# A change to a kernel

A Trainium2 kernel in raw Bass. Each change is traced through the code before it is run; then its result is given, and at the end why.

## The inputs

From the reference program:

~~~python
D_MODEL = 2048
BATCH = 1
SEQ = 512
DEPTH = 2
DEC_BATCH = 8
DEC_SEQ = 4
PAST_LEN = 4096
PAGE_SIZE = 128
N_MIXERS = 2
N_RWKV = (DEPTH + 1) // 2
N_HGRN = DEPTH // 2
RWKV_HEAD = 64
RWKV_HEADS = D_MODEL // RWKV_HEAD
RWKV_DECAY_LORA = max(32, int(round(1.8 * D_MODEL ** 0.5 / 32)) * 32)
RWKV_AAA_LORA = max(32, int(round(1.8 * D_MODEL ** 0.5 / 32)) * 32)
RWKV_MV_LORA = max(32, int(round(1.3 * D_MODEL ** 0.5 / 32)) * 32)
RWKV_GN_EPS = 1e-5 * RWKV_HEAD
N_SHIFT_MIX = 6
HGRN_EXPAND = 128
HGRN_HEADS = D_MODEL // HGRN_EXPAND
HGRN_DK = HGRN_EXPAND
HGRN_DV = D_MODEL // HGRN_HEADS
HGRN_CHUNK = 64
NORM_EPS = 1e-6
GATE_FLOOR = 1e-30
kernel_name = 'hybrid_rwkv7_hgrn2_decode_step'
_drawn_inputs = setup_inputs
def setup_inputs(seed: int = 0) -> dict:
    key = jax.random.key(seed)
    ks = jax.random.split(key, 32)
    f32 = jnp.float32
    D = D_MODEL
    nrm = lambda kk, shape, s: s * jax.random.normal(kk, shape, f32)
    return {
        'x_prompt': nrm(ks[0], (BATCH, SEQ, D), 1.0),
        'x_sample': nrm(ks[1], (DEC_BATCH, DEC_SEQ, D), 1.0),
        'state_rwkv_shift': nrm(ks[2], (N_RWKV, DEC_BATCH, D), 1.0),
        'state_rwkv_wkv': nrm(ks[3], (N_RWKV, DEC_BATCH, RWKV_HEADS, RWKV_HEAD, RWKV_HEAD), 0.5),
        'state_hgrn': nrm(ks[4], (N_HGRN, DEC_BATCH, HGRN_HEADS, HGRN_DK, HGRN_DV), 0.5),
        'norm_pre': 1.0 + nrm(ks[5], (DEPTH, D), 0.02),
        'norm_post': 1.0 + nrm(ks[6], (DEPTH, D), 0.02),
        'rwkv_mu': jax.random.uniform(ks[7], (N_RWKV, N_SHIFT_MIX, D), f32),
        'rwkv_w_in': nrm(ks[8], (N_RWKV, 4, D, D), D ** -0.5),
        'rwkv_w0': jax.random.uniform(ks[9], (N_RWKV, D), f32, -4.0, 1.0),
        'rwkv_w1': nrm(ks[10], (N_RWKV, D, RWKV_DECAY_LORA), D ** -0.5),
        'rwkv_w2': nrm(ks[11], (N_RWKV, RWKV_DECAY_LORA, D), 0.1 * RWKV_DECAY_LORA ** -0.5),
        'rwkv_a0': nrm(ks[12], (N_RWKV, D), 0.1),
        'rwkv_a1': nrm(ks[13], (N_RWKV, D, RWKV_AAA_LORA), D ** -0.5),
        'rwkv_a2': nrm(ks[14], (N_RWKV, RWKV_AAA_LORA, D), RWKV_AAA_LORA ** -0.5),
        'rwkv_v0': nrm(ks[15], (N_RWKV - 1, D), 0.1),
        'rwkv_v1': nrm(ks[16], (N_RWKV - 1, D, RWKV_MV_LORA), D ** -0.5),
        'rwkv_v2': nrm(ks[17], (N_RWKV - 1, RWKV_MV_LORA, D), RWKV_MV_LORA ** -0.5),
        'rwkv_k_k': 0.85 + nrm(ks[18], (N_RWKV, D), 0.05),
        'rwkv_k_a': 1.0 + nrm(ks[19], (N_RWKV, D), 0.05),
        'rwkv_r_k': nrm(ks[20], (N_RWKV, RWKV_HEADS, RWKV_HEAD), 0.1),
        'rwkv_ln_w': 1.0 + nrm(ks[21], (N_RWKV, D), 0.02),
        'rwkv_ln_b': nrm(ks[22], (N_RWKV, D), 0.01),
        'rwkv_w_o': nrm(ks[23], (N_RWKV, D, D), D ** -0.5),
        'hgrn_w_in': nrm(ks[24], (N_HGRN, D, 4 * D), D ** -0.5),
        'hgrn_lb_logits': nrm(ks[25], (N_HGRN, HGRN_HEADS * HGRN_DK), 0.5),
        'hgrn_norm_w': 1.0 + nrm(ks[26], (N_HGRN, HGRN_DV), 0.02),
        'hgrn_w_o': nrm(ks[27], (N_HGRN, D, D), D ** -0.5),
    }
def setup_inputs(seed=0):
    import zlib
    import numpy as np
    out = dict(_drawn_inputs(seed))
    spreads = {}
    factors = {'norm_post': 2.768,
     'rwkv_w1': 7.069,
     'rwkv_w2': 7.203,
     'rwkv_ln_w': 3.422,
     'rwkv_ln_b': 6.774,
     'hgrn_norm_w': 5.279}
    for name, (base, spread) in spreads.items():
        noise = np.random.default_rng([zlib.crc32(name.encode()), seed]).standard_normal(out[name].shape)
        drawn = base * np.exp(spread * noise) if base else spread * noise
        out[name] = __import__('jax').numpy.asarray(drawn.astype(out[name].dtype))
    for name, factor in factors.items():
        out[name] = (out[name] * factor).astype(out[name].dtype)
    return out
~~~

## The kernel

This version passes the check below. Parts that the changes do not touch are left out, as marked.

~~~python
from collections import namedtuple
from contextlib import ExitStack
import numpy as np
import concourse.bass as bass
from concourse import mybir
ALU = mybir.AluOpType
ACT = mybir.ActivationFunctionType
F32 = mybir.dt.float32
F32R = mybir.dt.float32r
P = 128
D = 2048
KT = D // P
# ... lines 13 to 15 left out
T = SEQ + SMP
# ... lines 17 to 83 left out
def rwkv(nc, keep, d):
    with ExitStack() as ctx:
        R = Region(nc, ctx, "w")
        params, eps = keep.params, keep.eps
        HP = 1 + SEQ + NB * (DS + 1)
        lora, raw, w_hi, w_lo, o = keep.lora, keep.raw, keep.w_hi, keep.w_lo, keep.o
# ... lines 90 to 100 left out
        hn, nxt = area.sb("h", [P, KT, HP]), area.sb("nxt", [P, KT, T])
        x = nxt
        over = Area(nc, "e", area.at)
        mix = [rstd, area.sb("mix1", [P, T])]
# ... lines 105 to 126 left out
        MT, Mak, Mrb, TiT, Ti, X = (early.sb(n, [P, SEQ]) for n in ("MT", "Mak", "Mrb", "TiT", "Ti", "X"))
        Btok, Ktok, Atok, Vtok = (early.sb(n, [P, SEQ]) for n in ("Btok", "Ktok", "Atok", "Vtok"))
        at_b = early.sb("at_b", [P, NB * (C + DS)])
        bds, kds = early.sb("bds", [P, C]), early.sb("kds", [P, C])
        Ms, toks = early.sb("Ms", [P, 4 * C]), early.sb("toks", [P, 3 * C])
        assert early.at <= nc.sbuf_usable_end
        zs = later.sb("zt", [P, T])
        ybuf, yc, ysq, rs = (later.sb(n, [P, T]) for n in ("ybuf", "yc", "ysq", "rs"))
        Mrk, R0, U0, TA, G, S, rhoE = (later.sb(n, [P, SEQ]) for n in ("Mrk", "R0", "U0", "TA", "G", "S", "rhoE"))
        Rs = later.sb("Rs", [P, HD])
        Us = [later.sb(f"Us{b}", [P, HD]) for b in range(2)]
        Um, Vm, Sd = (later.sb(n, [P, NB, HD]) for n in ("Um", "Vm", "Sd"))
        assert later.at <= early_at
        pair = [R.ps(f"pair{b}", [P, 2, 512]) for b in range(4)]
# ... lines 141 to 147 stand in the diff
                   "raw_in0 raw_in1 raw_hi raw_lo tile_ready evac stored0 stored1")
        s = R.sems("const_in r_in k_in0 k_in1 v_in z_in w2w_in w2a_in S0_in zeroed "
                   "ss_mm ksq ssm lnk rn lora_w lora_a sgw sga scan csx Wi We Wp W kf k2 rk bonus_mm bv kkn bb rho "
                   "at bt kt at_b bds kds "
                   "r0ta_mm r0 ta u0_mm u0 g_mm g wh_mm rhoe_mm rhoe chain_mm state y_mm y_ev eyed "
                   "strict_mm MT tit0 ti x_mm X yt_mm tit mak "
                   "incl_mm mrb mrk bk_mm btok ktok av_mm atok vtok "
                   "sm_mm sMs stoks sR_mm sR sMU_mm sU sy_mm sy Vm Um Sd sd_mm snew "
                   "mean_mm ysq yc var_mm lnv rs yn yb yz "
                   "wp_out ws_out o_in o_hi o_lo", "c")
        k_in = [s.k_in0, s.k_in1]
        X_AT = (0, 4, 8, 12, 14, 16)
        x_in = {X_AT[m]: sem for m, sem in enumerate((p.x_in0, p.x_in1, p.x_in2, p.x_in3, p.x_in4))}
        LAG = 6
        raw_in, stored, w1_in = [p.raw_in0, p.raw_in1], [p.stored0, p.stored1], [p.w1_in0, p.w1_in1]
        NPRJ = 4
        NT = NPRJ * KT
        NLORA = 2 * KT
        LORA_AT = {slot: range(4 * (slot - 2), 4 * slot - 4) for slot in range(2, 10)}
# ... lines 167 to 173 left out
        def groups(t, kt=None):
# ... lines 175 to 179 left out
        def rows(hh):
            return slice(HD * hh, HD * hh + HD)
        def q32(g):
            return slice(HC * g, HC * g + HC)
        def cut(t, c):
            return t[:, c * C:(c + 1) * C]
        def by_chunk(t, c0=0):
            return t[:, c0 * C:SEQ].rearrange("p (c t) -> p c t", t=C)
        def each(mask, c0=0):
            return mask[:, :].unsqueeze(1).broadcast_to([P, NCH - c0, C])
        @block.sync
        def _(sp):
            sp.dma_start(ones[:, :], keep.const("ones")).then_inc(p.ones_in, 16)
            for k0, k1 in zip(X_AT, X_AT[1:]):
# ... lines 194 to 202 stand in the diff
                sp.dma_start(rt[:, :], d.rkvz[0][j]).then_inc(s.r_in, 16)
            def load_v(j):
                sp.dma_start(vt[:, :], d.rkvz[2][j]).then_inc(s.v_in, 16)
            def load_w2w(j):
                sp.dma_start(w2[:, 0, :], d.w2[0][j]).then_inc(s.w2w_in, 16)
            def load_w2a(j):
                sp.dma_start(w2[:, 1, :], d.w2[1][j]).then_inc(s.w2a_in, 16)
            def load_state(j):
                sp.dma_start(S0[:, :, :], d.wkv[j]).then_inc(s.S0_in, 16)
            def first_pair(n):
                if n == 51:
                    sp.wait_ge(p.last_ready, 2)
                    sp.dma_start(d.last, last[:, :, :]).then_inc(p.last_out, 16)
                    sp.wait_ge(p.x_hi_ready, NT)
                    sp.wait_ge(p.x_lo_ready, NT)
# ... lines 218 to 227 left out
                elif n == 56:
                    sp.wait_ge(s.lora_w, 1)
                    load_w2w(1)
                elif n == 57:
                    sp.wait_ge(s.lora_a, 1)
                    load_w2a(1)
                elif n == 58:
# ... lines 235 to 238 left out
                elif n == 59:
# ... lines 240 to 242 left out
                elif n == 62:
                    sp.wait_ge(s.lora_w, 2)
                    load_w2w(2)
            for n in range(2, NT):
# ... lines 247 to 250 left out
                sp.dma_start(raw[n % 2][:, :], d.w_in[n]).then_inc(raw_in[n % 2], 16)
                first_pair(n)
                for i in LORA_AT.get(n - 3, ()):
# ... lines 254 to 261 left out
            sp.wait_ge(p.tile_ready, NT)
            for i in range(KT):
# ... lines 264 to 266 left out
                if i == KT - 3:
                    sp.wait_ge(p.raw_hi, NT)
                    sp.wait_ge(p.raw_lo, NT)
                    for b in range(2):
                        sp.dma_start(raw[b][:, :], d.rwkv_wo[b]).then_inc(s.o_in, 16)
# ... lines 272 to 294 left out
                    sp.wait_ge(s.bv, j + 1)
                    sp.wait_ge(s.av_mm, j + 1)
                    sp.wait_ge(s.sm_mm, j + 1)
                    load_v(h)
                if h + 1 < KT:
                    sp.wait_ge(s.lora_w, h + 1)
                    load_w2w(h + 1)
                if i >= 0:
                    sp.wait_ge(s.state, NCH * (i + 1))
                    sp.dma_start(d.wkv_p[i], cut(S, NCH - 1)).then_inc(s.wp_out, 16)
            for sem in (s.wp_out, s.ws_out):
                sp.wait_ge(sem, 16 * KT)
        def level_ps(j):
            return l_ps if j else c1_ps
# ... lines 309 to 319 stand in the diff
                pe.wait_ge(p.lora_mix, 2 * i + 2)
                pe.wait_ge(w1_in[i % 2], 16 * (i // 2 + 1))
                if i == 0:
                    pe.wait_ge(p.rstd_ready, 1)
                for a in range(2):
                    mm = pe.matmul(pair[2 + n][0:LORA, a, 0:TH], w1[i % 2][:, :],
                                   mix[i % 2][:, a * TH:(a + 1) * TH], start=(kt == 0), stop=(kt == KT - 1))
                mm.then_inc(p.lora_used, 1)
            def over_halves(lhsT, rhs):
                for a in range(2):
                    mm = pe.matmul(q[:, a, 0:TH], lhsT, rhs[:, a * TH:(a + 1) * TH], start=True, stop=True)
                return mm
            def quarter(out, o_half, lhsT, rhs, i_half, start=True, stop=True):
                return pe.matmul(out[rows(o_half)], lhsT[rows(i_half)], rhs[rows(i_half)], start=start, stop=stop,
# ... lines 334 to 359 left out
            def rank_a(j):
                pe.wait_ge(s.w2a_in, 16 * (j + 1))
                pe.wait_ge(s.sgw, j + 1)
                over_halves(w2[:, 1, :], lora[1]).then_inc(s.lora_a, 1)
# ... lines 364 to 493 left out
                over_halves(k.center[:, :], ybuf).then_inc(s.mean_mm, 1)
            def variance(i):
                pe.wait_ge(s.ysq, i + 1)
                pe.wait_ge(s.yc, i + 1)
                over_halves(k.bones[:, :], ysq).then_inc(s.var_mm, 1)
            def first_pair(n, kt):
                if (n, kt) == (51, 2):
                    pe.wait_ge(s.const_in, 16)
                    pe.wait_ge(p.lora_out, 2)
                    square_sum(0)
                elif (n, kt) == (51, 9):
                    rank_w(0)
                elif (n, kt) == (52, 8):
                    rank_a(0)
                elif (n, kt) == (53, 12):
                    bonus(0)
                elif (n, kt) == (54, 12):
                    strict(0)
                elif (n, kt) == (55, 5):
                    b_and_k_by_token(0)
                elif (n, kt) == (55, 11):
                    a_and_v_by_token(0)
                elif (n, kt) == (56, 3):
                    inclusive(0)
                elif (n, kt) == (56, 6):
                    square_sum(1)
                elif (n, kt) == (56, 13):
                    rank_w(1)
                elif 57 <= n < 57 + NL and kt == 3:
                    level_x(0, n - 56)
                elif 57 <= n < 57 + NL and kt == 9:
                    level_yt(0, n - 56)
                elif (n, kt) == (63, 4):
                    pe.wait_ge(p.evac, 63)
                    samples(0)
                elif (n, kt) == (63, 11):
                    sample_right(0)
            def first_three(n, kt):
                if kt == 0:
                    pe.wait_ge(p.raw_hi, n + 1)
                    pe.wait_ge(p.raw_lo, n + 1)
                    if n == 2:
                        pe.wait_ge(p.rstd_ready, 1)
                pe.wait_ge(p.x_hi_ready, kt + 1)
                pe.wait_ge(p.x_lo_ready, kt + 1)
                mm = dense_kt(pe, pair[(0, 1, 3)[n]], w_hi[n], w_lo[n], x_hi, x_lo, kt)
                if kt == KT - 1:
                    mm.then_inc(p.tile_ready, 1)
            for kt in range(3):
                first_three(0, kt)
            for kt in range(3):
                first_three(1, kt)
            for kt in range(3, KT):
                first_three(0, kt)
# ... lines 548 to 552 left out
            for n in range(3, NT):
# ... lines 554 to 557 left out
                steps = dict(zip((7, 10, 13, 15), LORA_AT.get(n - 1, ())))
                for kt in range(KT):
                    if n % KT == 0:
                        pe.wait_ge(p.x_hi_ready, n + kt + 1)
                        pe.wait_ge(p.x_lo_ready, n + kt + 1)
                    mm = dense_kt(pe, pair[b], w_hi[b], w_lo[b], x_hi, x_lo, kt)
                    if kt == KT - 1:
                        mm.then_inc(p.tile_ready, 1)
                    elif n % KT == KT - 1 and n != NT - 1:
                        mm.then_inc(p.kt_used, 1)
                    if kt in steps:
                        lora_step(steps[kt])
                    first_pair(n, kt)
            pe.wait_ge(p.evac, NT)
            for i in range(KT):
                j, h = i + 1, i + 2
                back, front, ahead = i >= 0, 0 <= j < KT, h < KT
                if front:
                    rank_a(j)
                if back:
                    sample_step(i, 0)
                    first_right(i)
                    sample_step(i, 1)
                    sample_step(i, 2)
                    g_and_value_y(i)
                    u_and_value_state(i)
                if front:
                    bonus(j)
                if back:
                    rho_rest(i)
                    u_state(i)
                    sample_states(i)
                    chain(i, 1)
                if front:
                    strict(j)
                if back:
                    chain(i, 2)
                if ahead:
# ... lines 596 to 599 left out
                if front:
# ... lines 601 to 607 left out
                if front:
# ... lines 609 to 612 left out
                if front:
# ... lines 614 to 619 left out
                if front:
# ... lines 621 to 624 left out
                if front:
# ... lines 626 to 629 left out
                if front:
# ... lines 631 to 634 left out
                if front:
                    level_x(j, 4)
                    inclusive(j)
                    level_yt(j, 4)
                if ahead:
                    rank_w(h)
                if back:
                    chain(i, 7)
                if front:
                    level_x(j, 5)
                    sample_right(j)
                    level_yt(j, 5)
        @block.scalar
        def _(act):
            for kt in range(0, KT, 2):
# ... lines 650 to 657 stand in the diff
                act.wait_ge(raw_in[n % 2], 16 * (n // 2 + 1))
                if n >= 3:
                    act.wait_ge(p.tile_ready, n - 1)
                act.copy(w_hi[2 if n == 2 else n % 2][:, :], raw[n % 2][:, :]).then_inc(p.raw_hi, 1)
            def own_sequence(dst, kt, n, sem):
                act.activation(dst[:, 0:SEQ], now(hn, kt), ACT.Copy, scale=omu[:, kt, n:n + 1]).then_inc(sem, 1)
            def own_part(dst, kt, n, sem):
                own_sequence(dst, kt, n, sem)
                act.activation(fours(dst[:, SEQ:T]), groups(hn, kt)[:, :, 1:], ACT.Copy, scale=omu[:, kt, n:n + 1]
                               ).then_inc(sem, 1)
            def evacuate(n):
                func = ACT.Silu if n // KT == NPRJ - 1 else ACT.Copy
                act.wait_ge(p.tile_ready, n + 1)
                act.wait_ge(stored[n % 2], 16 * (n // 2))
                act.activation(halves(stage[n % 2][:, :]), pair[3 if n == 2 else n % 2][:, :, 0:TH], func).then_inc(p.evac, 1)
                act.wait_ge(p.evac, n + 1)
                act.dma_start(d.rkvz[n // KT][n % KT], stage[n % 2][:, :]).then_inc(stored[n % 2], 16)
            def gate_w(j):
                act.wait_ge(s.lora_w, j + 1)
                if j:
                    act.wait_ge(s.at, j)
                act.activation(halves(csx[:, :]), q[:, :, 0:TH], ACT.Sigmoid, bias=par(params, "w0", j)).then_inc(s.sgw, 1)
# ... lines 680 to 686 left out
            def key_square(h):
                act.wait_ge(k_in[h % 2], 16 * (h // 2 + 1))
                act.activation(ksq[:, :], kt_[h % 2][:, :], ACT.Square, scale=par(params, "k_k", h)).then_inc(s.ksq, 1)
# ... lines 690 to 715 left out
            def first_pair(n):
                if n == 50:
                    act.wait_ge(p.x_lo_ready, NT)
                    key_square(0)
                elif n == 51:
                    key_root(0)
                elif n == 52:
                    gate_w(0)
                elif n == 53:
                    gate_a(0)
                    decay_before(0)
                elif n == 54:
                    key_square(1)
                    act.wait_ge(s.const_in, 16)
                    decay_after(0)
                elif n == 55:
                    b_and_k_tokens(0)
                    a_and_v_tokens(0)
                elif n == 56:
# ... lines 735 to 762 stand in the diff
                        act.activation(halves(lora[m][:, :]), pair[2 + m][0:LORA, :, 0:TH], func).then_inc(p.lora_out, 1)
                first_pair(n + 1)
                nx = n // KT + 1
                for kt in NEXT_AT.get(n, ()):
                    act.wait_ge(p.x_lo_ready, KT * (nx - 1) + kt + 1)
                    act.wait_ge(p.x_hi_ready, KT * (nx - 1) + kt + 1)
                    own_part(nxt[:, kt, :], kt, nx, p.nxt_u)
                if n % KT == KT - 2 and n != NT - 2:
                    for kt in range(KT):
                        act.wait_ge(p.nxt_ready, 2 * (KT * (nx - 1) + kt + 1))
                        if kt < KT - 1:
                            act.wait_ge(p.kt_used, (KT - 1) * (nx - 1) + kt + 1)
                        else:
                            act.wait_ge(p.tile_ready, n + 2)
                        act.copy(x_hi[:, kt, :], nxt[:, kt, :]).then_inc(p.x_hi_ready, 1)
            act.wait_ge(p.tile_ready, NT)
            for i in range(KT):
                j, h = i + 1, i + 2
                back, front, ahead = i >= 0, 0 <= j < KT, h < KT
                if front:
                    gate_w(j)
                if i == KT - 1:
                    act.wait_ge(s.o_in, 32)
                    for b in range(2):
                        act.copy(w_hi[b][:, :], raw[b][:, :]).then_inc(s.o_hi, 1)
                if back:
                    act.wait_ge(s.sR_mm, i + 1)
                    act.copy(Rs[:, :], cut(m_ps, 0)).then_inc(s.sR, 1)
                if front:
                    gate_a(j)
                if back:
                    act.wait_ge(s.r0ta_mm, i + 1)
                    act.copy(TA[:, C:], c1_ps[:, C:]).then_inc(s.ta, 1)
                    act.copy(R0[:, :], c0_ps[:, :]).then_inc(s.r0, 1)
                if front:
                    decay_before(j)
                if back:
                    act.wait_ge(s.u0_mm, i + 1)
                    act.copy(U0[:, :], c0_ps[:, :]).then_inc(s.u0, 1)
                if ahead:
                    key_square(h)
                if front:
# ... lines 805 to 808 left out
                if ahead:
                    key_root(h)
                if front:
# ... lines 812 to 815 left out
                if front:
                    a_and_v_tokens(j)
                if back:
                    act.wait_ge(s.mean_mm, i + 1)
                    act.activation(halves(ysq[:, :]), q[:, :, 0:TH], ACT.Square).then_inc(s.ysq, 1)
                    if i:
                        act.wait_ge(s.yz, i)
                    act.copy(halves(yc[:, :]), q[:, :, 0:TH]).then_inc(s.yc, 1)
                    act.wait_ge(s.var_mm, i + 1)
                    act.activation(halves(rs[:, :]), q[:, :, 0:TH], ACT.Ln, scale=1.0 / HD, bias=eps[:, 1:2]
                                   ).then_inc(s.lnv, 1)
                if front:
                    sample_tokens(j)
                if back:
                    act.wait_ge(s.lnv, i + 1)
                    act.activation(rs[:, :], rs[:, :], ACT.Exp, scale=-0.5).then_inc(s.rs, 1)
        @block.gpsimd
# ... lines 833 to 839 stand in the diff
            for t in (at_b, bds, kds):
                pool.memset(t[:, :], 0.0).then_inc(s.zeroed, 1)
            pool.wait_ge(s.const_in, 16)
            pool.wait_ge(p.tile_ready, NT)
            seq = k.seq[:, :].unsqueeze(2).broadcast_to([P, NB, HD])
            for i in range(-1, KT):
                j = i + 1
                if i >= 0:
                    pool.wait_ge(s.We, 2 * i + 2)
                    pool.wait_ge(s.S0_in, 16 * (i + 1))
                    if i:
                        pool.wait_ge(s.ws_out, 16 * i)
                    pool.tensor_tensor(Sd[:, :, :], S0[:, :, :],
                                       We[i % 2][:, NCH:].unsqueeze(2).broadcast_to([P, NB, HD]), ALU.mult
                                       ).then_inc(s.Sd, 1)
                    pool.wait_ge(s.stoks, i + 1)
                    pool.tensor_tensor(Vm[:, :, :], cut(toks, 2).unsqueeze(1).broadcast_to([P, NB, HD]), seq, ALU.mult
                                       ).then_inc(s.Vm, 1)
                    pool.wait_ge(s.sU, 3 * i + 3)
                    pool.tensor_tensor(Um[:, :, :], Us[0][:, :].unsqueeze(1).broadcast_to([P, NB, HD]), seq, ALU.mult
                                       ).then_inc(s.Um, 1)
# ... lines 861 to 870 stand in the diff
                dve.wait_ge(p.raw_hi, n + 1)
                if n >= 3:
                    dve.wait_ge(p.tile_ready, n - 1)
                b = 2 if n == 2 else n % 2
                dve.tensor_tensor(w_lo[b][:, :], raw[n % 2][:, :], w_hi[b][:, :].bitcast(F32),
                                  ALU.subtract).then_inc(p.raw_lo, 1)
            def ago_sequence(dst, kt, n, sem):
                dve.scalar_tensor_tensor(dst[:, 0:SEQ], ago(hn, kt), par(params, f"mu{n}", kt), dst[:, 0:SEQ],
                                         ALU.mult, ALU.add).then_inc(sem, 1)
            def add_ago(dst, kt, n, sem):
                mu = par(params, f"mu{n}", kt)
                ago_sequence(dst, kt, n, sem)
                dve.scalar_tensor_tensor(fours(dst[:, SEQ:T]), groups(hn, kt)[:, :, 0:DS], mu, fours(dst[:, SEQ:T]),
                                         ALU.mult, ALU.add).then_inc(sem, 1)
            def low_part(kt):
                dve.tensor_tensor(x_lo[:, kt, :], nxt[:, kt, :], x_hi[:, kt, :].bitcast(F32), ALU.subtract
                                  ).then_inc(p.x_lo_ready, 1)
            def link(i, c):
                dve.wait_ge(s.chain_mm, (NCH - 1) * i + c)
                dve.scalar_tensor_tensor(cut(S, c), cut(c0_ps, c), We[i % 2][:, c:c + 1], cut(S, c), ALU.mult, ALU.add
# ... lines 891 to 894 left out
            def add_tit(j, l):
                dve.wait_ge(s.yt_mm, NL * j + l)
                dve.tensor_tensor(TiT[:, :], level_ps(j)[:, :], TiT[:, :], ALU.add).then_inc(s.tit, 1)
# ... lines 898 to 903 left out
            def sample_u(i, n):
                dve.wait_ge(s.sMU_mm, 3 * i + n + 1)
                dve.tensor_tensor(Us[n % 2][:, :], cut(m_ps, 0), Rs[:, :], ALU.add).then_inc(s.sU, 1)
# ... lines 907 to 914 left out
            def decay_sum(j):
                dve.wait_ge(s.sgw, j + 1)
                dve.tensor_tensor_scan(cs[:, :], k.reset[:, :], csx[:, :], 0.0, ALU.mult, ALU.add).then_inc(s.scan, 1)
# ... lines 918 to 923 left out
            def new_key(j):
                dve.wait_ge(k_in[j % 2], 16 * (j // 2 + 1))
                dve.wait_ge(s.kf, j + 1)
                dve.scalar_tensor_tensor(k2[:, :], k2[:, :], 1.0, kt_[j % 2][:, :], ALU.add, ALU.mult).then_inc(s.k2, 1)
# ... lines 928 to 978 left out
            def first_pair(n):
                if n == 51:
                    dve.wait_ge(p.x_hi_ready, NT)
                    key_floor(0)
                elif n == 52:
# ... lines 984 to 986 left out
                elif n == 53:
# ... lines 988 to 992 left out
                elif n == 54:
                    removal(0)
                    bonus_out(0)
                    dve.wait_ge(s.zeroed, 3)
                    sample_inputs(0)
                    decayed_r(0)
                elif n == 55:
                    first_inverse(0)
                    key_matrix(0)
                elif n == 56:
                    removal_matrix(0)
                    key_floor(1)
                elif 57 <= n < 57 + NL:
                    if n == 57:
                        key_unit(1)
                    mask_x(0, n - 56)
                    if n - 56 < NL:
                        add_tit(0, n - 56)
                        turn_ti(0, n - 56)
                elif n == NT - 1:
                    sample_masks(0)
            dve.wait_ge(p.rstd_ready, 1)
            smp = x[:, :, SEQ:T]
            by_seq = smp.rearrange("p k (b j) -> p k b j", j=DS)
            tmp = stage[0][:, 0:KT * SMP].rearrange("p (k b j) -> p k b j", b=NB, j=DS)
            def every(t, n):
                return t[:, :, n:n + 1].unsqueeze(3).broadcast_to([P, KT, NB, DS])
# ... lines 1020 to 1028 stand in the diff
            own_rows(1)
            dve.wait_ge(p.shifted, 1)
            dve.wait_ge(p.h_smp, 1)
# ... lines 1032 to 1041 stand in the diff
            split_lo(0)
            for kt in range(1, KT + 1):
                if kt < KT:
                    dve.wait_ge(p.h_ready, kt + 1)
                    dve.wait_ge(p.u_ready, kt + 1)
                    ago_sequence(nxt[:, kt, :], kt, 0, p.mix_ready)
                if kt + 1 < KT:
                    own_rows(kt + 1)
                dve.wait_ge(p.x_hi_ready, kt)
                dve.wait_ge(p.mix_ready, kt)
                dve.wait_ge(p.s_mix, 1)
                low_part(kt - 1)
                if kt == 2:
                    split_lo(1)
                elif kt == 6:
# ... lines 1057 to 1068 stand in the diff
                    dve.wait_ge(p.nxt_u, 2 * (KT * (nx - 1) + kt + 1))
                    add_ago(nxt[:, kt, :], kt, nx, p.nxt_ready)
                if n % KT == KT - 2 and n != NT - 2:
                    for kt in range(KT):
                        dve.wait_ge(p.x_hi_ready, KT * nx + kt + 1)
                        dve.wait_ge(p.nxt_ready, 2 * (KT * (nx - 1) + kt + 1))
                        low_part(kt)
            dve.wait_ge(p.tile_ready, NT)
            for i in range(KT):
                j, h = i + 1, i + 2
                back, front, ahead = i >= 0, 0 <= j < KT, h < KT
                if front:
                    decay_sum(j)
                if back:
# ... lines 1083 to 1087 left out
                if front:
# ... lines 1089 to 1091 left out
                if front:
# ... lines 1093 to 1096 left out
                if front:
                    bonus_rows(j)
                if back:
                    dve.wait_ge(s.g_mm, i + 1)
                    dve.tensor_tensor(by_chunk(G, 1), by_chunk(c1_ps, 1), each(k.eye, 1), ALU.add).then_inc(s.g, 1)
                if front:
                    inputs_by_decay(j)
                if back:
                    dve.wait_ge(s.rhoe_mm, i + 1)
                    dve.tensor_tensor(rhoE[:, C:], c1_ps[:, C:], rho[:, C:SEQ], ALU.add).then_inc(s.rhoe, 1)
                if front:
# ... lines 1108 to 1115 left out
                if front:
                    bonus_out(j)
                if back:
                    dve.wait_ge(s.sd_mm, i + 1)
                    dve.wait_ge(s.Sd, i + 1)
                    dve.tensor_tensor(Sd[:, :, :].rearrange("p b v -> p (b v)"), m_ps[:, :],
                                      Sd[:, :, :].rearrange("p b v -> p (b v)"), ALU.add).then_inc(s.snew, 1)
                    link(i, 2)
                if front:
# ... lines 1125 to 1127 left out
                if ahead:
                    key_floor(h)
                if front:
# ... lines 1131 to 1134 left out
                if front:
# ... lines 1136 to 1139 left out
                if front:
# ... lines 1141 to 1143 left out
                if front:
                    add_tit(j, 2)
                    turn_ti(j, 2)
                if ahead:
                    key_unit(h)
                if front:
# ... lines 1150 to 1159 left out
                if i == KT - 1:
                    for b in range(2):
                        dve.wait_ge(s.o_hi, b + 1)
                        dve.tensor_tensor(w_lo[b][:, :], raw[b][:, :], w_hi[b][:, :].bitcast(F32), ALU.subtract
                                          ).then_inc(s.o_lo, 1)
                if back:
# ... lines 1166 to 1171 left out
                    dve.scalar_tensor_tensor(yc[:, :], yc[:, :], par(params, "ln_b", i), bv[i % 2][:, :], ALU.add, ALU.add
                                             ).then_inc(s.yb, 1)
                if front:
                    mask_x(j, 5)
                if back:
                    dve.wait_ge(s.yb, i + 1)
                    dve.wait_ge(s.z_in, 16 * (i + 1))
                    if i == 0:
                        dve.wait_ge(p.last_out, 16)
                        for b in range(2):
                            dve.wait_ge(stored[b], 16 * (NT // 2))
                    dve.tensor_tensor(o[:, i, :], yc[:, :], zs[:, :], ALU.mult).then_inc(s.yz, 1)
def trunk(nc, keep, d):
    with ExitStack() as ctx:
# ... lines 1186 to 1192 left out
        raw, w_hi, w_lo, o = keep.raw, keep.w_hi, keep.w_lo, keep.o
# ... lines 1194 to 1207 left out
        x1_row = rows + [raw[b][:, T * i:T * i + T] for b in range(2) for i in range(3)]
# ... lines 1209 to 1214 left out
        s = R.sems("const_in " + " ".join(f"x_in{n}" for n in range(KT)) + " "
                   "raw_in0 raw_in1 raw_hi raw_lo tile_ready evac hi lo "
                   "sq_ready sq_used acc ss_mm ln rstd scaled t x1 x1_out y y_out "
                   "zeroed lb_a lb_b states_in s_out sn_out "
                   "sig f1 f2 kg qr q1 zs kx qx ex lev_mm lev_ev s_ev a_ev "
                   "vt_mm vtok kt_mm ktok kv_mm S o_mm so_mm o_ev osq os_mm oln ors sd vm sn_mm sn on yz")
        x_in = list(s[1:1 + KT])
        raw_in = [s.raw_in0, s.raw_in1]
        H0, H1 = KT, 5 * KT
        NT = 6 * KT
# ... lines 1225 to 1239 left out
        def _(sp):
            def weights(g):
# ... lines 1242 to 1244 left out
                sp.dma_start(raw[g % 2][:, :], weight_tile(g)).then_inc(raw_in[g % 2], 16)
# ... lines 1246 to 1254 left out
            for kt in range(NR):
                sp.dma_start(x_row[kt], d.xT[kt]).then_inc(x_in[kt], 16)
            for g in range(4, H0 + 3):
                weights(g)
            for kt in range(NR, KT):
                sp.wait_ge(s.x1, kt - NR + 1)
                sp.dma_start(x_row[kt], d.xT[kt]).then_inc(x_in[kt], 16)
# ... lines 1262 to 1285 left out
            for kt in range(NR):
                sp.dma_start(x1_row[kt], d.x1[kt]).then_inc(x_in[kt], 16)
            for g in range(H1 + 4, NT):
                weights(g)
            sp.wait_ge(s.raw_hi, NT - 2)
            sp.wait_ge(s.raw_lo, NT - 2)
            for kt in range(NR, KT):
                sp.dma_start(x1_row[kt], d.x1[kt]).then_inc(x_in[kt], 16)
# ... lines 1294 to 1299 left out
        def _(pe):
            def begin(g):
# ... lines 1302 to 1307 left out
                elif g >= H1 + 2:
# ... lines 1309 to 1314 left out
            def dense(g, steps):
                begin(g)
                for kt in range(KT):
                    part(g, kt)
                    if kt in steps:
                        steps[kt]()
            def two_dense(g, first_x, steps):
                for n in range(KT + LAG):
# ... lines 1323 to 1331 left out
                    if n in steps:
                        steps[n]()
# ... lines 1334 to 1345 left out
            def next_sums(n):
# ... lines 1347 to 1350 left out
                mm.then_inc(s.ss_mm if n == KT - 1 else s.sq_used, 1)
            def level(e, n):
# ... lines 1353 to 1356 left out
                elif n == 1:
# ... lines 1358 to 1365 left out
                elif e:
# ... lines 1367 to 1379 left out
                elif n == 6:
# ... lines 1381 to 1478 left out
            for g in range(H1 + 2, NT - 1):
                dense(g, {})
            dense(NT - 1, {8: lambda: out_sums(2, 2 * KT - 4)})
            out_last(2, KT - 1).then_inc(s.ss_mm, 1)
        @block.scalar
        def _(act):
            def split_hi(g):
                act.wait_ge(raw_in[g % 2], 16 * (g // 2))
                act.wait_ge(s.tile_ready, g - 1)
                act.copy(w_hi[g % 2][:, :], raw[g % 2][:, :]).then_inc(s.raw_hi, 1)
            def square(q, n, src):
                if q == 1:
                    if n >= 2:
                        act.wait_ge(s.sq_used, n - 1)
                elif n >= 3:
# ... lines 1494 to 1497 left out
                act.activation(src if src is dst else (halves(dst[:, :]) if src.shape[1] == 2 else dst[:, :]), src, ACT.Square
# ... lines 1499 to 1524 left out
            for g in range(H0):
# ... lines 1526 to 1528 left out
                split_hi(g + 2)
# ... lines 1530 to 1572 left out
            def out_copy(e):
# ... lines 1574 to 1580 left out
                act.activation(sq[:, :], o[:, e, :], ACT.Square).then_inc(s.osq, 1)
# ... lines 1582 to 1590 left out
            for e in range(KT):
                n = H0 + 4 * e
                if e:
# ... lines 1594 to 1596 left out
                    split_hi(n + 2)
                    act.wait_ge(s.evac, n + 2)
                    silu(qr, s.qr)
                    split_hi(n + 3)
                else:
                    act.wait_ge(s.tile_ready, n + 1)
                    act.copy(halves(F[:, :]), pair[n % 2][:, :, 0:TH]).then_inc(s.evac, 1)
                    split_hi(n + 2)
# ... lines 1605 to 1610 left out
                    split_hi(n + 3)
                split_hi(n + 4)
# ... lines 1613 to 1617 left out
                if e < KT - 1:
                    act.wait_ge(s.evac, n + 4)
                    silu(zs, s.zs)
                    split_hi(n + 5)
# ... lines 1622 to 1624 left out
            split_hi(H1 + 1)
# ... lines 1626 to 1636 left out
            for g in range(H1, NT):
                if g == NT - 1:
                    act.activation(warm[:, :], eps[:, 0:1], ACT.Ln)
                out_tile(2, g, "post1")
                if g + 2 < NT:
                    split_hi(g + 2)
            root(2, rstd)
        @block.gpsimd
        def _(pool):
            for t in (A, Dg, As):
                pool.memset(t[:, :], 0.0).then_inc(s.zeroed, 1)
# ... lines 1648 to 1662 left out
        def _(dve):
            def split_lo(g):
                dve.wait_ge(s.raw_hi, g - 1)
                dve.wait_ge(s.tile_ready, g - 1)
                dve.tensor_tensor(w_lo[g % 2][:, :], raw[g % 2][:, :], w_hi[g % 2][:, :].bitcast(F32),
                                  ALU.subtract).then_inc(s.raw_lo, 1)
            def add_square(q, n):
# ... lines 1670 to 1672 left out
                dve.tensor_tensor(acc[:, :], acc[:, :], squares[n % 2][:, :], ALU.add).then_inc(s.acc, 1)
# ... lines 1674 to 1702 left out
            dve.tensor_scalar(oml[:, :], lb[:, :], -1.0, 1.0, ALU.mult, ALU.add).then_inc(s.lb_a, 1)
            dve.wait_ge(s.lb_a, 5)
            for g in range(H0 - 1):
                if g:
                    add_square(0, g)
                split_lo(g + 2)
            last_tile(0, H0 - 1, "post0")
            split_lo(H0 + 1)
            for kt in range(KT + 1):
# ... lines 1712 to 1715 left out
                if kt < KT:
                    dve.wait_ge(x_in[kt], 16)
                    dve.wait_ge(s.t, kt + 1)
                    dve.tensor_tensor(o[:, kt, :], o[:, kt, :], x_row[kt], ALU.add).then_inc(s.x1, 1)
            dve.wait_ge(s.const_in, 16 * len(names))
            dve.wait_ge(s.zeroed, 3)
            split_lo(H0 + 2)
# ... lines 1723 to 1728 left out
            def gate(e):
                lb_e, oml_e = (t[:, e:e + 1] for t in (lb, oml))
                dve.wait_ge(s.sig, 2 * e + 2)
                dve.tensor_scalar(F[:, :], F[:, :], oml_e, lb_e, ALU.mult, ALU.add).then_inc(s.f1, 1)
# ... lines 1733 to 1742 left out
            def widen(e, l):
# ... lines 1744 to 1756 left out
                elif l == 2:
# ... lines 1758 to 1780 left out
            def chain(e):
# ... lines 1782 to 1787 left out
                for c in range(1, 4):
                    dve.wait_ge(s.S, 4 * e + c)
                    dve.scalar_tensor_tensor(S[c][:, :], S[c - 1][:, :], E[7][:, c:c + 1], blk(tok_ps, c),
                                             ALU.mult, ALU.add).then_inc(s.S, 1)
            def sample_states(e):
                for hb, src in enumerate((lev_ps[1], tok_ps)):
# ... lines 1794 to 1796 left out
                    dve.tensor_tensor(half_s, src[:, :], half_s, ALU.add).then_inc(s.sn, 1)
# ... lines 1798 to 1805 left out
            for e in range(KT):
                n = H0 + 4 * e
                if e:
# ... lines 1809 to 1811 left out
                    split_lo(n + 2)
# ... lines 1813 to 1823 left out
                split_lo(n + 3)
# ... lines 1825 to 1833 left out
                split_lo(n + 4)
# ... lines 1835 to 1838 left out
                if e < KT - 1:
                    chain(e)
                    scaled_out(n + 3, zs)
                    split_lo(n + 5)
# ... lines 1843 to 1846 left out
            split_lo(H1 + 1)
# ... lines 1848 to 1854 left out
            for g in range(H1, NT - 1):
                if g > H1:
                    add_square(2, g - H1)
                if g + 2 < NT:
                    split_lo(g + 2)
            last_tile(2, NT - 1, "post1")
            for kt in range(KT):
                normed(1, kt, H1)
                dve.wait_ge(x_in[kt], 32)
                dve.wait_ge(s.t, KT + kt + 1)
                dve.tensor_tensor(o[:, kt, :], o[:, kt, :], x1_row[kt], ALU.add).then_inc(s.y, 1)
# ... lines 1866 to 1913 left out
def program(nc, d, col):
    with ExitStack() as ctx:
        R = Region(nc, ctx, "keep")
        keep = named(
            params=R.sb("params", [P, KT, NPAR]), eps=R.sb("eps", [P, 4]),
            lora=[R.sb(f"lora{n}", [LORA, T]) for n in range(2)],
            raw_at=nc.sbuf_base, raw=[R.sb(f"raw{b}", [P, D]) for b in range(2)],
# ... lines 1921 to 1926 left out
def kernel(**inputs):
# ... lines 1928 to 1955 left out
    d = named(
# ... lines 1957 to 1964 left out
        w_in=give("w_in", np.concatenate([weight_tiles(g["rwkv_w_in"][0, n]) for n in range(4)])),
# ... lines 1966 to 1987 left out
~~~

## The check

Each version is built for the chip and then run in the instruction-level simulator with its race detector on. The run must end, and the outputs must be finite and agree with the reference within bounds. A version can fail by a data race, a semaphore race, a deadlock, NaN or inf, wrong values, a read of memory that it has not written, or a refusal by the build. The simulator fills memory that was never written with NaN and refuses most reads of bytes that still belong to an earlier tile. The race detector takes semaphore waits and drains, with what follows from them, as order. Queue order serves between TensorE's matmuls and transposes, except in the row-tile case below; on another engine it does not order a compute instruction's write after an earlier compute instruction's read, whatever the distance. It also counts as data races, when nothing orders them, two engines on one PSUM bank and 32-partition quadrant, reads included; two matmuls from different row tiles of one tiling mode into one bank and quadrant; and two Pool instructions in which different Q7 cores both read or both write the same 16 partitions, the cores being counted from each operand's start partition. A wait on an engine's compute instruction covers its earlier compute instructions. Most reads of SBUF or PSUM bytes last written under another tensor's name are refused, padding included.

## Change 1, to the kernel above

~~~diff
--- before.py
+++ after.py
@@ -141,7 +141,7 @@
         q = pair[2]
         l_ps, m_ps, c0_ps, y_ps, c1_ps, f_ps = (pair[b][:, n, :] for b, n in ((0, 0), (0, 1), (1, 0), (1, 1), (3, 0), (3, 1)))
         p = R.sems("ones_in x_in0 x_in1 x_in2 x_in3 x_in4 par_in shift_in omu zeroed w1_in0 w1_in1 "
-                   "sq_even sq_odd sq_used ln_ready rstd_ready hs_scaled h_smp s_own s_ago s_mix "
+                   "sq_even sq_odd sq_pair sq_used ln_ready rstd_ready hs_scaled h_smp s_own s_ago s_mix "
                    "h_ready shifted last_ready last_out "
                    "u_ready mix_ready x_hi_ready x_lo_ready kt_used nxt_u nxt_ready "
                    "lora_u lora_mix lora_used lora_out "
@@ -194,9 +194,9 @@
                 sp.dma_start(x[:, k0:k1, :], d.xT[k0:k1].rearrange("k p c -> p k c")).then_inc(x_in[k0], 16)
             sp.dma_start(eps[:, :], keep.const("eps")).then_inc(p.par_in, 16)
             sp.dma_start(params[:, :, :], d.params).then_inc(p.par_in, 16)
+            sp.dma_start(raw[0][:, :], d.w_in[0]).then_inc(raw_in[0], 16)
             sp.dma_start(shift[:, :, :], d.shiftT).then_inc(p.shift_in, 16)
-            for n in range(2):
-                sp.dma_start(raw[n][:, :], d.w_in[n]).then_inc(raw_in[n], 16)
+            sp.dma_start(raw[1][:, :], d.w_in[1]).then_inc(raw_in[1], 16)
             def load_k(j):
                 sp.dma_start(kt_[j % 2][:, :], d.rkvz[1][j]).then_inc(k_in[j % 2], 16)
             def load_r(j):
@@ -309,11 +309,11 @@
         @block.tensor
         def _(pe):
             pe.wait_ge(p.ones_in, 16)
-            for kt in range(KT):
-                pe.wait_ge((p.sq_even, p.sq_odd)[kt % 2], kt // 2 + 1)
+            for kt in range(0, KT, 2):
+                pe.wait_ge(p.sq_pair, kt // 2 + 1)
                 for a in range(2):
                     mm = pe.matmul(pair[2][:, a, 0:TH], ones[:, :], hn[:, kt, 1 + a * TH:1 + (a + 1) * TH],
-                                   start=(kt == 0), stop=(kt == KT - 1))
+                                   start=(kt == 0), stop=(kt == KT - 2))
                 mm.then_inc(p.sq_used, 1)
             def lora_step(i):
                 n, kt = i // KT, i % KT
@@ -650,8 +650,10 @@
                 if kt in x_in:
                     act.wait_ge(x_in[kt], 16)
                 act.activation(hn[:, kt, 1:1 + T], x[:, kt, :], ACT.Square).then_inc(p.sq_even, 1)
+                if kt % 4 == 0:
+                    act.activation(hn[:, kt + 1, 1:1 + T], x[:, kt + 1, :], ACT.Square).then_inc(p.sq_odd, 1)
             act.wait_ge(p.par_in, 32)
-            act.wait_ge(p.sq_used, KT)
+            act.wait_ge(p.sq_used, KT // 2)
             recip_root(act, halves(rstd[:, :]), pair[2][:, :, 0:TH], 1.0 / D, eps[:, 0:1],
                        p.ln_ready, p.rstd_ready, 1)
             def split_hi(n):
@@ -735,28 +737,34 @@
                     key_root(1)
                 elif n == NT - 1:
                     sample_tokens(0)
-            split_hi(0)
             act.wait_ge(p.omu, 1)
             for kt in range(KT + 1):
                 if kt < KT:
                     act.wait_ge(p.h_ready, kt + 1)
                     own_sequence(nxt[:, kt, :], kt, 0, p.u_ready)
                 if kt == 0:
+                    split_hi(0)
+                elif kt == 1:
                     split_hi(1)
                     act.wait_ge(p.s_mix, 1)
-                else:
+                if kt:
                     act.wait_ge(p.mix_ready, kt)
                     act.copy(x_hi[:, kt - 1, :], nxt[:, kt - 1, :]).then_inc(p.x_hi_ready, 1)
                 if kt == 5:
                     split_hi(2)
-            for n in range(NT):
-                evacuate(n)
-                if 1 <= n < NT - 2:
-                    split_hi(n + 2)
+            def lora_own(n):
                 for i in LORA_AT.get(n, ()):
                     if i >= 2:
                         act.wait_ge(p.lora_used, i - 1)
                     own_part(mix[i % 2], i % KT, 4 + i // KT, p.lora_u)
+            for n in range(NT):
+                evacuate(n)
+                if n == 2:
+                    lora_own(n)
+                if 1 <= n < NT - 2:
+                    split_hi(n + 2)
+                if n != 2:
+                    lora_own(n)
                 for m, func in ((0, ACT.Tanh), (1, ACT.Copy)):
                     if n == 6 + 4 * m:
                         act.wait_ge(p.lora_used, (m + 1) * KT)
@@ -833,7 +841,7 @@
         def _(pool):
             pool.memset(hn[:, :, 0:1], 0.0).then_inc(p.zeroed, 1)
             pool.wait_ge(p.shift_in, 16)
-            pool.wait_ge(p.sq_used, KT)
+            pool.wait_ge(p.sq_used, KT // 2)
             pool.tensor_copy(groups(hn)[:, :, :, 0], shift[:, :, :]).then_inc(p.shifted, 1)
             pool.wait_ge(p.x_hi_ready, NT)
             pool.wait_ge(p.x_lo_ready, NT)
@@ -861,10 +869,16 @@
         @block.vector
         def _(dve):
             mu0 = PAR.index("mu0")
-            for kt in range(1, KT, 2):
-                if kt - 1 in x_in:
-                    dve.wait_ge(x_in[kt - 1], 16)
-                dve.tensor_tensor(hn[:, kt, 1:1 + T], x[:, kt, :], x[:, kt, :], ALU.mult).then_inc(p.sq_odd, 1)
+            for kt in range(0, KT, 2):
+                if kt in x_in:
+                    dve.wait_ge(x_in[kt], 16)
+                if kt % 4:
+                    dve.tensor_tensor(hn[:, kt + 1, 1:1 + T], x[:, kt + 1, :], x[:, kt + 1, :], ALU.mult
+                                      ).then_inc(p.sq_odd, 1)
+                dve.wait_ge(p.sq_even, kt // 2 + 1)
+                dve.wait_ge(p.sq_odd, kt // 2 + 1)
+                dve.tensor_tensor(hn[:, kt, 1:1 + T], hn[:, kt, 1:1 + T], hn[:, kt + 1, 1:1 + T], ALU.add
+                                  ).then_inc(p.sq_pair, 1)
             dve.wait_ge(p.par_in, 32)
             dve.tensor_scalar(omu[:, :, :], params[:, :, mu0:mu0 + 6], -1.0, 1.0, ALU.mult, ALU.add).then_inc(p.omu, 1)
             def split_lo(n):
@@ -1020,9 +1034,13 @@
             def own_rows(kt):
                 dve.scalar_tensor_tensor(now(hn, kt), x[:, kt, 0:SEQ], par(params, "pre0", kt), rstd[:, 0:SEQ],
                                          ALU.mult, ALU.mult).then_inc(p.h_ready, 1)
+            own_rows(0)
             dve.tensor_tensor(smp, smp, rstd[:, SEQ:T].unsqueeze(1).broadcast_to([P, KT, SMP]), ALU.mult
                               ).then_inc(p.hs_scaled, 1)
-            own_rows(0)
+            dve.wait_ge(p.zeroed, 1)
+            dve.wait_ge(p.h_ready, 1)
+            dve.wait_ge(p.u_ready, 1)
+            ago_sequence(nxt[:, 0, :], 0, 0, p.mix_ready)
             dve.wait_ge(p.hs_scaled, 1)
             dve.tensor_tensor(groups(hn)[:, :, :, 1:], by_seq, every(params, PAR.index("pre0")), ALU.mult
                               ).then_inc(p.h_smp, 1)
@@ -1032,10 +1050,6 @@
             dve.tensor_tensor(tmp, groups(hn)[:, :, :, 0:DS], every(params, mu0), ALU.mult).then_inc(p.s_ago, 1)
             dve.wait_ge(p.omu, 1)
             dve.tensor_tensor(by_seq, groups(hn)[:, :, :, 1:], every(omu, 0), ALU.mult).then_inc(p.s_own, 1)
-            dve.wait_ge(p.zeroed, 1)
-            dve.wait_ge(p.h_ready, 1)
-            dve.wait_ge(p.u_ready, 1)
-            ago_sequence(nxt[:, 0, :], 0, 0, p.mix_ready)
             dve.wait_ge(p.s_own, 1)
             dve.wait_ge(p.s_ago, 1)
             dve.tensor_tensor(by_seq, by_seq, tmp, ALU.add).then_inc(p.s_mix, 1)
@@ -1057,12 +1071,17 @@
                     split_lo(2)
             dve.tensor_copy(last[:, :, 0:1], hn[:, :, SEQ:SEQ + 1]).then_inc(p.last_ready, 1)
             dve.tensor_copy(last[:, :, 1:], groups(hn)[:, :, :, DS]).then_inc(p.last_ready, 1)
-            for n in range(NT):
-                if 1 <= n < NT - 2:
-                    split_lo(n + 2)
+            def lora_ago(n):
                 for i in LORA_AT.get(n, ()):
                     dve.wait_ge(p.lora_u, 2 * i + 2)
                     add_ago(mix[i % 2], i % KT, 4 + i // KT, p.lora_mix)
+            for n in range(NT):
+                if n == 2:
+                    lora_ago(n)
+                if 1 <= n < NT - 2:
+                    split_lo(n + 2)
+                if n != 2:
+                    lora_ago(n)
                 first_pair(n + 1)
                 nx = n // KT + 1
                 for kt in NEXT_AT.get(n, ()):
~~~

### Trace

1. The hunks, in the diff's order.
   - Semaphore list: adds `sq_pair`.
   - SP: the load of `raw[0]` moves ahead of `shift`; `raw[1]` stays after it.
   - PE square sum: 8 even kt instead of 16, waiting on `sq_pair`, `stop` at KT - 2, into `pair[2]`; `sq_used` ends at 8.
   - ACT squares: also writes row kt + 1 when kt % 4 == 0, incrementing `sq_odd`; its wait becomes `KT // 2`.
   - ACT mixing: `split_hi(0)` and `split_hi(1)` move by one trip; `lora_own` precedes `split_hi(4)` at n = 2.
   - Pool: the `sq_used` wait becomes `KT // 2`.
   - DVE squares: squares row kt + 1 when kt % 4 is nonzero, then adds row kt + 1 into row kt.
   - DVE start: `own_rows(0)` and `ago_sequence` for row 0 move up.
   - DVE main loop: `lora_ago` precedes `split_lo(4)` at n = 2.

2. SP order. Does the earlier `raw[0]` load break a count? `raw_in[0]` still receives one 16 for tile 0 and `shift_in` one 16. ACT needs `raw_in[0]` at 16 for tile 0. The same SP instructions precede the n = 2 loop. The counts are unchanged.

3. PE sum. Trips are kt = 0, 2, ..., 14, with waits `sq_pair` >= 1, 2, ..., 8. Only DVE increments `sq_pair`, once per trip. `start` is at kt = 0 and `stop` at kt = 14, and 14 is KT - 2. `sq_used` reaches 8, and ACT and Pool both wait for `KT // 2` = 8. The sum over all 16 rows is complete if each even row holds its pair's sum. That depends on the adds.

4. Who squares which row. ACT does all even rows with `sq_even`, plus rows 1, 5, 9, 13 with `sq_odd`. DVE does rows 3, 7, 11, 15, also with `sq_odd`. All 16 rows are covered once. The final counts are 8 and 8. So `sq_odd` has two incrementing engines.

5. Do the waits on `sq_odd` name their increments? DVE runs `dve.wait_ge(p.sq_odd, kt // 2 + 1)`.
   - kt = 0: wants 1. DVE has issued no square, so ACT's row 1 must be among the increments that meet it.
   - kt = 2: DVE issues the row 3 square and then waits for 2. The intended pair is row 1 (ACT) and row 3 (DVE). ACT's order is rows 0, 1, 2, 4, 5, 6, 8, 9, and so on, and its only waits in that loop are `act.wait_ge(x_in[kt], 16)` at kt = 0, 4, 8, 12, 14. Nothing from DVE holds ACT back, so row 5 can complete before row 3. The count 2 can then come from rows 1 and 5.
   - kt = 6: wants 4. Rows 1, 3, 5, 7 are intended, but ACT's rows 9 and 13 can stand in for 7.
   - kt = 14: wants 8, the total, so all must have arrived.

6. Does another wait close kt = 2? The wait just before it, `dve.wait_ge(p.sq_even, kt // 2 + 1)`, wants 2 and covers ACT through row 2. It says nothing about DVE's own row 3. The next instruction reads `hn[:, kt + 1, 1:1 + T]`, which is row 3, written by the preceding DVE square. The Trainium skill's VectorE page says that the gap between DVE instructions does not make a same-engine read-after-write safe, so the semaphore is the only order here. Its count does not single out the DVE increment. The wait is ambiguous between ACT's row 5 and DVE's row 3, increments from two engines with no order between them. The row 3 read is exposed for the same reason.

7. ACT runs without DVE, so the ambiguity follows from the program's orders and not from a rare timing. Whether row 5 really overtakes row 3 on one schedule depends on the arrival of `x_in` at kt = 4, but nothing forbids it.

8. Row 0 moved up. Is `x` (which is `nxt`) overwritten early? `own_rows(0)` reads `x[:, 0, 0:SEQ]` and raises `h_ready`; ACT waits `h_ready` >= 1 before writing `nxt[:, 0, :]` there; `ago_sequence` waits `u_ready` >= 1, `h_ready` and `zeroed`. The sample scaling touches columns SEQ:T only. ACT needs `omu`, issued by DVE earlier, before this. No cycle and no overlap appears.

9. ACT trips. At kt = 0 ACT does the row 0 copy and then `split_hi(0)`; at kt = 1 it waits `h_ready` 2, from `own_rows(1)`, which now follows `ago_sequence` for row 0. That needs only `u_ready` 1, already issued. Then `split_hi(1)` and `s_mix` come before the first `x_hi` copy, as needed. `split_lo(0)` follows `s_mix` on DVE and needs `raw_hi` 1, which ACT raises without needing `s_mix`. This closes.

10. n = 2 swap. `lora_own(2)` has i = 0..3; i = 2 waits `lora_used` >= 1 and i = 3 waits 2. PE gives these inside tile 3 at kt = 7 and 10. Tile 3's splits ran at n = 1 on both engines, so `split_hi(4)` is not needed first. SP issues `w1` for i = 0..3 in its n = 5 trip; its wait lines there are left out. No printed line makes a cycle.

11. Weighing. Step 5 stands on printed lines: a wait on `sq_odd` can be met by increments of two unordered engines, at kt = 2 and again at kt = 6 and 10. The consequent unordered read of row 3 is the same fault seen through data, while the ambiguous count is its source. Wrong values would need the stale read to happen. The forecast is a semaphore race at `sq_odd`, with a data race report the nearest alternative.

Verdict before the run: it fails with a semaphore race (chance of passing: 6 in 100).

### Result

The version failed with a semaphore race.

~~~text
SemaphoreRace: Activation (I-17278) increments semaphore 113:w_sq_odd from 2 to 3 and is not ordered after DVE (I-19223)'s wait for it >= 2, which can be met by DVE (I-19220) (incremented it to 2) and also by this update: on hardware the wait may pass after either.
~~~

## Trying a fix

Steps 5 and 6 found this fault at kt = 2: DVE I-19220 is row 3's square, DVE I-19223 waits for `w_sq_odd` >= 2, and Activation I-17278, row 5's square, is the unordered update from 2 to 3. Each engine's squares need their own semaphore.

~~~diff
--- before.py
+++ after.py
@@ -652,5 +652,5 @@
                 act.activation(hn[:, kt, 1:1 + T], x[:, kt, :], ACT.Square).then_inc(p.sq_even, 1)
                 if kt % 4 == 0:
-                    act.activation(hn[:, kt + 1, 1:1 + T], x[:, kt + 1, :], ACT.Square).then_inc(p.sq_odd, 1)
+                    act.activation(hn[:, kt + 1, 1:1 + T], x[:, kt + 1, :], ACT.Square).then_inc(p.sq_even, 1)
             act.wait_ge(p.par_in, 32)
             act.wait_ge(p.sq_used, KT // 2)
@@ -876,6 +876,6 @@
                     dve.tensor_tensor(hn[:, kt + 1, 1:1 + T], x[:, kt + 1, :], x[:, kt + 1, :], ALU.mult
                                       ).then_inc(p.sq_odd, 1)
-                dve.wait_ge(p.sq_even, kt // 2 + 1)
-                dve.wait_ge(p.sq_odd, kt // 2 + 1)
+                    dve.wait_ge(p.sq_odd, kt // 4 + 1)
+                dve.wait_ge(p.sq_even, 3 * (kt // 4) + 2 + kt % 4 // 2)
                 dve.tensor_tensor(hn[:, kt, 1:1 + T], hn[:, kt, 1:1 + T], hn[:, kt + 1, 1:1 + T], ALU.add
                                   ).then_inc(p.sq_pair, 1)
~~~

ACT alone now raises `sq_even`, DVE alone `sq_odd`. The `sq_even` waits become 2, 3, 5, 6, 8, 9, 11, 12, covering both ACT rows of a pair; the `sq_odd` waits at kt = 2, 6, 10, 14 become 1, 2, 3, 4. Totals of 12 and 4 match the squares, and no semaphore is added. The remaining risk is a left-out user of either count, or a later fault in the reordered starts. Chance of passing: 88 in 100.

The patched version passed the check.

The run confirms that the patched version passes the whole check; it was not run on a chip. The patch cures the fault, adds no extra order and keeps the shared squaring and the pair sums. The two edits were tested together. The forecast's "covering both ACT rows of a pair" is true only at kt = 0, 4, 8, 12; at kt = 2, 6, 10, 14 ACT squares one row of the pair.

## Why change 1 failed

The deciding rule is the message's: an increment that could meet a wait in place of one that the wait is meant to count must be ordered after the wait or after the increments that it is meant to count. An increment ordered after the wait, or after the increments that the wait counted, would be safe; ACT's loop waits only on `x_in`, so row 5 has neither order. Before the change DVE alone raised `sq_odd` and ACT alone `sq_even`, so each count named its squares.

A chip could be harmed (not run): if row 5 meets the count first, the add reads row 3 directly behind its square, and the VectorE page says a same-engine read-after-write without a semaphore can be stale.

The trace in hindsight. Step 5 decided it: at kt = 2 "The count 2 can then come from rows 1 and 5". Recounted, its wait values 1, 2, 4 and 8 at kt = 0, 2, 6 and 14 hold, and so do step 4's four odd rows on each side. Step 6 rightly found that `sq_even` >= 2 covers only ACT's rows and leaves row 3 unnamed. The failing run settles the semaphore fault, but not whether the data read of row 3 would be reported on its own. Step 10 rested partly on left-out SP wait lines; the patched version leaves those lines and the swap at n = 2 as they were, and its run ended, so no deadlock lay there.

To carry over. When a change splits work so that two engines raise one semaphore, check at each intermediate wait whether the other engine's later increments could supply the count; a wait for the full total, a semaphore per engine, or an order that holds the other engine's later increments behind the wait or behind the increments that it is meant to count makes the count name the instruction meant.
